# Filler matmuls in idle stretches of the tensor engine across three phases, and a later wait for the output stores in the expert phase

A Trainium2 kernel in raw Bass, reviewed for correctness before it was run.

## The reference

~~~python
import jax, jax.numpy as jnp
from jax import lax
import numpy as np
D_MODEL = 1024
BATCH = 1
SEQ = 2048
DEPTH = 1
CONV_CH = D_MODEL // 2
CONV_K = 3
N_HEADS = 8
HEAD_DIM = 64
ATTN_W = N_HEADS * HEAD_DIM
Q_BLOCK = 128
IN_WIDTH = 3 * CONV_CH + 3 * ATTN_W + 2 * D_MODEL
N_EXPERTS = 16
N_GROUPS = 4
EXPERTS_PER_GROUP = N_EXPERTS // N_GROUPS
TOP_K = 2
EXPERT_FF = 512
MOE_BLOCK = 128
LN_EPS = 1e-5
DN_ALPHA = (2 * DEPTH) ** 0.25
DN_BETA = (8 * DEPTH) ** -0.25
kernel_name = 'hybrid_conv_stickbreak_groupmoe_deepnorm_adaln'
def layer_norm(h, g, b):
    hf = h.astype(jnp.float32)
    mu = jnp.mean(hf, axis=-1, keepdims=True)
    var = jnp.mean(jnp.square(hf - mu), axis=-1, keepdims=True)
    y = (hf - mu) * lax.rsqrt(var + LN_EPS) * g.astype(jnp.float32) + b.astype(jnp.float32)
    return y.astype(h.dtype)
def causal_dwconv(h, w):
    S = h.shape[1]
    hp = jnp.pad(h, ((0, 0), (CONV_K - 1, 0), (0, 0)))
    out = w[CONV_K - 1] * h
    for j in range(CONV_K - 1):
        out = out + w[j] * hp[:, j:j + S]
    return out
def stick_breaking_attention(q, k, v):
    S = q.shape[2]
    scale = HEAD_DIM ** -0.5
    outs = []
    for i in range(S // Q_BLOCK):
        q0 = i * Q_BLOCK
        end = q0 + Q_BLOCK
        qb = q[:, :, q0:end]
        kb = k[:, :, :end]
        vb = v[:, :, :end]
        z = jnp.einsum('bhqd,bhkd->bhqk', qb, kb, preferred_element_type=jnp.float32) * scale
        t_idx = q0 + jnp.arange(Q_BLOCK)[:, None]
        s_idx = jnp.arange(end)[None, :]
        mask = s_idx < t_idx
        log1m = jnp.where(mask, jax.nn.log_sigmoid(-z), 0.0)
        between = lax.cumsum(log1m, axis=3, reverse=True) - log1m
        attn = jnp.where(mask, jnp.exp(jax.nn.log_sigmoid(z) + between), 0.0)
        outs.append(jnp.einsum('bhqk,bhkd->bhqd', attn.astype(vb.dtype), vb))
    return jnp.concatenate(outs, axis=2)
def token_mixer(u, w_in, w_conv, w_a, w_b, w_o):
    Bn, Sn, _ = u.shape
    proj = u @ w_in
    cuts = np.cumsum([CONV_CH, CONV_CH, CONV_CH, ATTN_W, ATTN_W, ATTN_W, D_MODEL])
    cb, cc, cx, q, k, v, ga, gb = jnp.split(proj, cuts, axis=-1)
    y_a = (cb * causal_dwconv(cc * cx, w_conv)) @ w_a
    heads = lambda t: t.reshape(Bn, Sn, N_HEADS, HEAD_DIM).transpose(0, 2, 1, 3)
    o = stick_breaking_attention(heads(q), heads(k), heads(v))
    y_b = o.transpose(0, 2, 1, 3).reshape(Bn, Sn, ATTN_W) @ w_b
    merged = jax.nn.sigmoid(ga) * y_a + jax.nn.sigmoid(gb) * y_b
    return merged @ w_o
def moe_ffn(u, w_router, b_router, w_gate, w_up, w_down):
    Bn, Sn, D = u.shape
    N = Bn * Sn
    xf = u.reshape(N, D)
    aff = jax.nn.sigmoid((xf @ w_router).astype(jnp.float32))
    sel = (aff + b_router.astype(jnp.float32)).reshape(N, N_GROUPS, EXPERTS_PER_GROUP)
    grp_score = lax.top_k(sel, TOP_K)[0].sum(-1)
    g_idx = jnp.argmax(grp_score, axis=-1)
    in_grp = jnp.take_along_axis(sel, g_idx[:, None, None], axis=1)[:, 0]
    _, local = lax.top_k(in_grp, TOP_K)
    e_idx = g_idx[:, None] * EXPERTS_PER_GROUP + local
    gates = jnp.take_along_axis(aff, e_idx, axis=1)
    gates = gates / jnp.sum(gates, axis=-1, keepdims=True)
    A = N * TOP_K
    flat_e = e_idx.reshape(A).astype(jnp.int32)
    flat_tok = jnp.repeat(jnp.arange(N, dtype=jnp.int32), TOP_K)
    flat_w = gates.reshape(A)
    order = jnp.argsort(flat_e)
    s_e = flat_e[order]
    s_tok = flat_tok[order]
    s_w = flat_w[order]
    counts = jnp.bincount(flat_e, length=N_EXPERTS)
    pad_counts = (counts + MOE_BLOCK - 1) // MOE_BLOCK * MOE_BLOCK
    pad_end = jnp.cumsum(pad_counts)
    pad_start = pad_end - pad_counts
    start = jnp.cumsum(counts) - counts
    dest = pad_start[s_e] + (jnp.arange(A, dtype=jnp.int32) - start[s_e])
    n_blocks = -(-A // MOE_BLOCK) + N_EXPERTS
    P = n_blocks * MOE_BLOCK
    row_tok = jnp.full((P,), N, dtype=jnp.int32).at[dest].set(s_tok)
    x_ext = jnp.concatenate([xf, jnp.zeros((1, D), xf.dtype)], axis=0)
    x_blocks = x_ext[row_tok].reshape(n_blocks, MOE_BLOCK, D)
    block_start = jnp.arange(n_blocks, dtype=jnp.int32) * MOE_BLOCK
    block_exp = jnp.clip(jnp.searchsorted(pad_end, block_start, side='right'), 0, N_EXPERTS - 1)
    def expert_block(args):
        xb, e = args
        h = jax.nn.silu(xb @ w_gate[e]) * (xb @ w_up[e])
        return h @ w_down[e]
    y_blocks = lax.map(expert_block, (x_blocks, block_exp))
    y_sorted = y_blocks.reshape(P, D)[dest]
    out = jax.ops.segment_sum(y_sorted.astype(jnp.float32) * s_w[:, None], s_tok, num_segments=N)
    return out.astype(u.dtype).reshape(Bn, Sn, D)
def setup_inputs(seed: int = 0) -> dict:
    key = jax.random.key(seed)
    ks = jax.random.split(key, 20)
    nrm = lambda k, shape: jax.random.normal(k, shape, jnp.float32)
    col_scale = jnp.concatenate([
        jnp.ones((2 * CONV_CH,), jnp.float32), jnp.full((CONV_CH,), DN_BETA, jnp.float32),
        jnp.ones((2 * ATTN_W,), jnp.float32), jnp.full((ATTN_W,), DN_BETA, jnp.float32),
        jnp.ones((2 * D_MODEL,), jnp.float32)])
    return {
        'x': nrm(ks[0], (BATCH, SEQ, D_MODEL)),
        'c': nrm(ks[1], (BATCH, D_MODEL)),
        'w_ada': nrm(ks[2], (DEPTH, D_MODEL, 6 * D_MODEL)) * D_MODEL ** -0.5,
        'b_ada': 0.02 * nrm(ks[3], (DEPTH, 6 * D_MODEL)),
        'w_in': nrm(ks[4], (DEPTH, D_MODEL, IN_WIDTH)) * D_MODEL ** -0.5 * col_scale,
        'w_conv': nrm(ks[5], (DEPTH, CONV_K, CONV_CH)) * CONV_K ** -0.5,
        'w_a': nrm(ks[6], (DEPTH, CONV_CH, D_MODEL)) * CONV_CH ** -0.5,
        'w_b': nrm(ks[7], (DEPTH, ATTN_W, D_MODEL)) * ATTN_W ** -0.5,
        'w_o': nrm(ks[8], (DEPTH, D_MODEL, D_MODEL)) * D_MODEL ** -0.5 * DN_BETA,
        'ln1_g': 1.0 + 0.02 * nrm(ks[9], (DEPTH, D_MODEL)),
        'ln1_b': 0.02 * nrm(ks[10], (DEPTH, D_MODEL)),
        'w_router': nrm(ks[11], (D_MODEL, N_EXPERTS)) * D_MODEL ** -0.5,
        'b_router': 0.01 * nrm(ks[12], (N_EXPERTS,)),
        'w_gate': nrm(ks[13], (DEPTH, N_EXPERTS, D_MODEL, EXPERT_FF)) * D_MODEL ** -0.5,
        'w_up': nrm(ks[14], (DEPTH, N_EXPERTS, D_MODEL, EXPERT_FF)) * D_MODEL ** -0.5,
        'w_down': nrm(ks[15], (DEPTH, N_EXPERTS, EXPERT_FF, D_MODEL)) * EXPERT_FF ** -0.5 * DN_BETA,
        'ln2_g': 1.0 + 0.02 * nrm(ks[16], (DEPTH, D_MODEL)),
        'ln2_b': 0.02 * nrm(ks[17], (DEPTH, D_MODEL)),
    }
def reference(x, c, w_ada, b_ada, w_in, w_conv, w_a, w_b, w_o, ln1_g, ln1_b,
              w_router, b_router, w_gate, w_up, w_down, ln2_g, ln2_b):
    for l in range(DEPTH):
        mod = jax.nn.silu(c) @ w_ada[l] + b_ada[l]
        sh1, sc1, g1, sh2, sc2, g2 = [m[:, None, :] for m in jnp.split(mod, 6, axis=-1)]
        u = x * (1.0 + sc1) + sh1
        mix = token_mixer(u, w_in[l], w_conv[l], w_a[l], w_b[l], w_o[l])
        x = layer_norm(DN_ALPHA * x + g1 * mix, ln1_g[l], ln1_b[l])
        u2 = x * (1.0 + sc2) + sh2
        ffn = moe_ffn(u2, w_router, b_router, w_gate[l], w_up[l], w_down[l])
        x = layer_norm(DN_ALPHA * x + g2 * ffn, ln2_g[l], ln2_b[l])
    return x
_drawn_inputs = setup_inputs
def setup_inputs(seed=0):
    import zlib
    import numpy as np
    out = dict(_drawn_inputs(seed))
    spreads = {}
    factors = {}
    for name, (base, spread) in spreads.items():
        noise = np.random.default_rng([zlib.crc32(name.encode()), seed]).standard_normal(out[name].shape)
        drawn = base * np.exp(spread * noise) if base else spread * noise
        out[name] = __import__('jax').numpy.asarray(drawn.astype(out[name].dtype))
    for name, factor in factors.items():
        out[name] = (out[name] * factor).astype(out[name].dtype)
    return out
~~~

## The kernel before

This version passed the check below.

Parts that the change does not touch are left out, as marked.

~~~python
from contextlib import ExitStack
import concourse.bass as bass
from concourse import mybir
F32 = mybir.dt.float32
F32R = mybir.dt.float32r
I32 = mybir.dt.int32
U32 = mybir.dt.uint32
ALU = mybir.AluOpType
ACT = mybir.ActivationFunctionType
AX = mybir.AxisListType
P = 128
NB = 512
D = 1024
S = 2048
KD = D // P
NT = S // P
TB = S // NB
CH = 512
HEADS = 8
HD = 64
AW = HEADS * HD
KC = CH // P
E = 16
G = 4
EG = E // G
FF = 512
KF = FF // P
CAP = S + P
BLOCKS = 2 * S // P + E
META = 3 * P * P
ROWS = BLOCKS + 6
EPS = 1e-5
ALPHA = 2.0 ** 0.25
BIG = 1e30
WQ, QW = 4, D // 4
CHUNKS, PIECE = KD + KF, 2
PIECES = CHUNKS // PIECE
LO_AHEAD = 4
SLOTS = 7
FIRST_MOD = 2 * D // NB
NJ = 6 * KD
FIRST_COLS = FIRST_MOD * NB // P
SH1, SC1, G1, SH2, SC2, G2 = (KD * i for i in range(6))
class Scope:
# ... lines 45 to 47 left out
    def sb(self, name, shape, dt=F32):
        return self.ctx.enter_context(self.nc.sbuf_tensor(f"{self.tag}_{name}", shape, dt))
    def ps(self, name, shape, dt=F32):
        return self.ctx.enter_context(self.nc.psum_tensor(f"{self.tag}_{name}", shape, dt))
    def sem(self, name):
        sem = self.nc.alloc_semaphore(f"{self.tag}_{name}")
# ... lines 54 to 57 left out
    used.clear()
    nc.all_engine_barrier()
def f32(ap):
    return ap.bitcast(F32)
def wait_apart(eng, mark, sem, value):
    eng.wait_ge(sem, value)
    eng.sem_inc(mark, 1)
def product(pe, out, pairs, first, last):
    for n, (a, b) in enumerate(pairs):
        mm = pe.matmul(out, a, b, start=first and n == 0, stop=last and n == len(pairs) - 1,
                       skip_group_check=True)
    return mm
def past(eng, sem, value):
    if value > 0:
        eng.wait_ge(sem, value)
def flat(stay, half):
    return stay[:, half]
def branch_raw(stay):
    return flat(stay, 0).rearrange("p (q n k w) -> p q n k w", q=WQ, n=2, k=KC)
def load_branch_w(sp, i, w_a, w_b, stay, w_in):
    q, n = divmod(i, 2)
    sp.dma_start(branch_raw(stay)[:, q, n], (w_a, w_b)[n].rearrange("l (k p) n -> (l p) k n", p=P)[
        :, :, q * QW:(q + 1) * QW]).then_inc(w_in[i], 16)
def load_conv(sp, tb, early, conv_t, conv_in):
    sp.dma_start(early[:].rearrange("p (k t) -> p k t", k=KC), conv_t.rearrange("(k p) t -> p k t", p=P)[
# ... lines 83 to 123 left out
def front(nc, used, keep, stage, xr, ring, ahead_of, x, c, w_ada, b_ada, w_conv, w_in, u, u_in, u_saved, qk_hi, qk_lo, v_tok, halves):
    ident, mod, conv_cols, csilu, one = (keep[n] for n in ("ident", "mod", "conv_cols", "csilu", "one"))
    VR = NJ + KD + 3 * KC
    MW = FIRST_MOD * NB
    QW, QKW = 3 * AW, 2 * AW
    QKT = QKW // P
    UNITS = QKT + NB // P
    AB, TR = 4, 4
    RS = 4
    MH, WH = MW // 2, QW // 2
    c_q = 3 * CH
    with ExitStack() as ctx:
# ... lines 136 to 166 left out
        def _(sp):
# ... lines 168 to 202 left out
            for n in range(TB * UNITS):
                tb, i = divmod(n, UNITS)
                sp.wait_ge(m["dve_out"], n + 1)
                sp.wait_ge(m["act_out"], n + 1)
                if i < QKT:
                    rows, cols = slice(i * P, (i + 1) * P), slice(tb * NB, (tb + 1) * NB)
                    sp.dma_start(qk_hi[rows, cols], stage[:, n % 2, 0:NB]).then_inc(stored[n % 2], 16)
                    sp.dma_start(qk_lo[rows, cols], stage[:, n % 2, NB:2 * NB]).then_inc(stored[n % 2], 16)
                else:
                    t = tb * (NB // P) + i - QKT
                    for half in range(2):
                        sp.dma_start(v_tok[t * P:(t + 1) * P, half * HEADS // 2:(half + 1) * HEADS // 2, :],
                                     stage[:, n % 2, half * NB:(half + 1) * NB].rearrange("p (h d) -> p h d", d=2 * HD)
                                     ).then_inc(stored[n % 2], 16)
                if n in FILL_AT:
                    load_fill(FILL_AT.index(n))
                if n - 2 in FILL_AT:
                    keep_fill(FILL_AT.index(n - 2))
                if n == TB * UNITS - 10:
                    sp.wait_ge(m["turned"], KD * TB)
                    for i in range(2):
                        sp.wait_ge(stored[i], 32 * UNITS)
                    ahead_of.load_k0(sp, 0, qk_hi, qk_lo)
                if n == TB * UNITS - 9:
# ... lines 227 to 401 left out
AHEAD = 2
GROUPS = [-(-(t + 1) // 4) for t in range(NT)]
GR_BEFORE = [sum(GROUPS[:t]) for t in range(NT + 1)]
NS = GR_BEFORE[NT]
PG = NT // 2
PAIR_GROUPS = [GROUPS[2 * g + 1] for g in range(PG)]
PG_BEFORE = [sum(PAIR_GROUPS[:g]) for g in range(PG + 1)]
NV = PG_BEFORE[PG]
CYCLE = ("cx", "cc", "gate", "cb", "gate", "gate", "gate")
UNITS_HEAD = 2 * len(CYCLE)
FILL_BASE, FILL_STEP = 3.0, 0.5
FRONT_FILL = UNITS_HEAD
FILL_AT = [10 + 2 * n for n in range(FRONT_FILL)]
# ... lines 415 to 422 left out
def mixer(nc, used, keep, first, w_in, w_ada, w_a, w_b, stay, early, ahead, u, u_in, u_saved, qk_hi, qk_lo, v_tok, halves, conv_t, gate_t, o_t,
          mod_rows):
    ident, mod, csilu, one, conv_cols = (keep[n] for n in ("ident", "mod", "csilu", "one", "conv_cols"))
    PAIR = 2 * P
    SCALE = HD ** -0.5
    ZB, TR, RING = 3, 2, 8
    U_FROM, U_COUNTS = 4, (16, 2 * KD * 16, 2 * KD * 16 + 16, 4 * KD * 16)
    FILL = fill_plan()
    ALL_UNITS = HEADS * UNITS_HEAD
    TB_UNITS = 2 * UNITS_HEAD
    KINDS = [CYCLE[n % len(CYCLE)] for n in range(ALL_UNITS)]
    ON_ACT = [k in ("cx", "gate") for k in KINDS]
# ... lines 435 to 456 left out
    with ExitStack() as ctx:
# ... lines 458 to 488 left out
        def _(sp):
# ... lines 490 to 592 left out
            store_o(HEADS * PG - 1)
            sp.wait_ge(m["row_out"], 1)
            sp.dma_start(mod_rows.rearrange("(r p) -> r p", p=P), mod_t[:]).then_inc(m["row_stored"], 16)
            sp.wait_ge(m["row_stored"], 16)
            for i in range(2):
                sp.wait_ge(o_stored[i], 16 * (HEADS * PG // 2))
                sp.wait_ge(g_stored[i], 16 * (KINDS.count("gate") // 2))
                sp.wait_ge(c_stored[i], 16 * (KINDS.count("cb") // 2))
        @block.gpsimd
        def _(pool):
# ... lines 603 to 609 left out
            def low_w(n):
                if FRONT_FILL <= n < TB_UNITS:
                    pool.wait_ge(m["w_hi_done"], n - FRONT_FILL + 1)
                    pool.tensor_tensor(w_lo[:, n % 2], raw[:, n % 2], f32(w_hi[:, n % 2]), ALU.subtract
                                       ).then_inc(m["w_lo_done"], 1)
# ... lines 615 to 630 left out
        def _(pe):
# ... lines 632 to 684 left out
            def fill(h, slot):
                for q in FILL[slot]:
# ... lines 687 to 689 left out
                    if k == 0:
# ... lines 691 to 695 left out
                        if n >= 2:
                            if ON_ACT[n - 2]:
                                pe.wait_ge(m["act_out"], outs(True, n - 1))
                            else:
                                pe.wait_ge(m["dve_out"], outs(False, n - 1))
                        if n % TB_UNITS == 0:
                            pe.wait_ge(u_in[tb % 2], U_COUNTS[tb])
# ... lines 703 to 719 left out
                        if t % 2 == 1 and r > 0:
                            values(h, t // 2, r - 1)
                        if t % 2 == 0 and r == 0 and t > 0:
                            values(h, t // 2 - 1, PAIR_GROUPS[t // 2 - 1] - 1)
                        ha, ta = ahead_of(h, t)
                        scores(ha, ta, ahead_banks(h, t, r))
                        fill(h, GR_BEFORE[t] + r)
                values(h, PG - 1, PAIR_GROUPS[PG - 1] - 1)
                sum_mod(h)
            pe.wait_ge(m["mod_step"], 2)
            pe.wait_ge(m["lo_done"], HEADS * NS)
            pe.transpose(p_t[0:NJ, 0, 0:P], mod[:], ident[:]).then_inc(m["row_turned"], 1)
        @block.scalar
        def _(act):
            def high_w(n):
                if FRONT_FILL <= n < TB_UNITS:
                    act.wait_ge(raw_in[n % 2], 16 * ((n - FRONT_FILL) // 2) + 16)
                    past(act, m["filled"], n - 1)
                    past(act, halves_kept[n % 2], 32 * ((n - FRONT_FILL) // 2))
                    act.activation(w_hi[:, n % 2], raw[:, n % 2], ACT.Copy).then_inc(m["w_hi_done"], 1)
            def sigmoids(h, t, banks):
                for c in banks:
                    n = GR_BEFORE[t] + c
                    a, b = c * NB, min((t + 1) * P, (c + 1) * NB)
                    act.wait_ge(m["z_done"], h * NS + n + 1)
# ... lines 745 to 762 left out
            def out_unit(n):
                if KINDS[n] == "cx":
                    act.wait_ge(m["filled"], n + 1)
                    past(act, m["dve_out"], outs(False, n))
                    act.activation(cx[:], acc[:, n % 2], ACT.Copy).then_inc(m["act_out"], 1)
                elif KINDS[n] == "gate":
                    i = kind_no("gate", n)
                    act.wait_ge(m["filled"], n + 1)
                    past(act, g_stored[i % 2], 16 * (i // 2))
                    act.activation(g_out[:, i % 2], acc[:, n % 2], ACT.Sigmoid).then_inc(m["act_out"], 1)
            for t in range(AHEAD):
                sigmoids(0, t, range(GROUPS[t]))
# ... lines 775 to 784 left out
        def _(dve):
# ... lines 786 to 811 left out
            def out_unit(n):
                j = place(n)[1]
                if KINDS[n] == "cc":
                    i = kind_no("cc", n)
                    dve.wait_ge(m["filled"], n + 1)
                    dve.wait_ge(m["act_out"], outs(True, n))
                    past(dve, m["conv_step"], 3 * i)
                    past(dve, m["carry_step"], 2 * i)
                    dve.tensor_copy(gated[:, 0:2], carry[:, j]).then_inc(m["carry_step"], 1)
                    dve.tensor_tensor(gated[:, 2:NB + 2], acc[:, n % 2], cx[:], ALU.mult).then_inc(m["dve_out"], 1)
                    dve.wait_ge(m["carry_step"], 2 * i + 1)
                    dve.wait_ge(m["dve_out"], outs(False, n + 1))
                    dve.tensor_copy(carry[:, j], gated[:, NB:NB + 2]).then_inc(m["carry_step"], 1)
                    past(dve, m["dve_out"], outs(False, n))
# ... lines 826 to 832 left out
                elif KINDS[n] == "cb":
# ... lines 834 to 836 left out
                    past(dve, c_stored[i % 2], 16 * (i // 2))
                    dve.tensor_tensor(c_out[:, i % 2], acc[:, n % 2], conv[:], ALU.mult).then_inc(m["dve_out"], 1)
            def add_mod(n):
                h, k = divmod(n, KD)
# ... lines 841 to 872 left out
            dve.wait_ge(m["row_turned"], 1)
            dve.tensor_copy(mod_t[:], p_t[0:NJ, 0, 0:P]).then_inc(m["row_out"], 1)
def load_rows(sp, t, early, m_t, a_in):
    sp.dma_start(early[:].rearrange("p (s k t) -> p s k t", s=2, k=KD)[:, t % 2], m_t.rearrange("(k p) t -> p k t", p=P)[
        :, :, t * P:(t + 1) * P]).then_inc(a_in[t % 2], 16)
def branch_outputs(nc, used, keep, stay, early, ahead, conv_t, o_t, gate_t, w_o, mod_rows, m_t):
    RB = 4
    with ExitStack() as ctx:
# ... lines 881 to 897 left out
        def _(sp):
# ... lines 899 to 901 left out
            def load_gates(tb, d):
                sp.wait_ge(m["prod_done"], 2 * (tb * KD + d) + 2)
                sp.dma_start(gates[:, d % RB], gate_v[d * P:(d + 1) * P, :, tb * NB:(tb + 1) * NB]
                             ).then_inc(g_in[d % RB], 16)
            def load_w_o(k):
                sp.wait_ge(m["w_lo_done"], k + 1)
# ... lines 908 to 910 left out
            for tb in range(TB):
                for d in range(KD):
# ... lines 913 to 923 left out
                    if tb == TB - 1 and d in (4, 5):
                        sp.wait_ge(m["b_lo_done"], 2 * TB)
                        for i in range(2):
                            sp.wait_ge(stored[i], 16 * (KD // 2 + 1))
                        load_rows(sp, d - 4, early, m_t, ahead["a"])
        @block.tensor
        def _(pe):
            def half(tb, par, d, n):
                q, cols = d * P // QW, slice(d * P % QW, d * P % QW + P)
                pe.wait_ge(m["w_lo_done"], 2 * q + n + 1)
                if n == 0:
                    pe.wait_ge(m["prod_done"], 2 * (tb * KD + d) + 2)
                if d == 0:
                    pe.wait_ge(m["b_lo_done"], 2 * tb + n + 1)
                for k in range(KC):
                    hi, lo = w_hi[:, q, n, k, cols], w_lo[:, q, n, k, cols]
                    mm = product(pe, acc[:, d % RB, n], ((hi, b_hi[:, par, n, k]), (hi, b_lo[:, par, n, k]),
                                                         (lo, b_hi[:, par, n, k])), k == 0, k == KC - 1)
                if n == 1:
                    mm.then_inc(m["pe_done"], 1)
            for n in range(2):
                for d in range(2):
                    half(0, 0, d, n)
            for d in range(2, KD):
                for n in range(2):
                    half(0, 0, d, n)
            for d in range(KD):
                for n in range(2):
                    half(1, 1, d, n)
            with pe.Fori(1, TB // 2) as i:
                for par in range(2):
                    for d in range(KD):
                        for n in range(2):
                            half(2 * i + par, par, d, n)
        @block.scalar
        def _(act):
            def high_w(i):
                q, n = divmod(i, 2)
                act.wait_ge(w_in[i], 16)
                act.activation(w_hi[:, q, n], w_raw[:, q, n], ACT.Copy).then_inc(m["w_hi_done"], 1)
            def high_b(tb, n):
                act.wait_ge(b_in[n], 16 * tb + 16)
                act.activation(b_hi[:, tb % 2, n], b_raw[n], ACT.Copy).then_inc(m["b_hi_done"], 1)
            def store(tb, d):
                act.wait_ge(m["sum_done"], tb * KD + d + 1)
                act.dma_start(m_t[d * P:(d + 1) * P, tb * NB:(tb + 1) * NB], prod[:, d % 2, 0]
                              ).then_inc(stored[d % 2], 16)
            high_w(0)
            high_b(0, 0)
# ... lines 973 to 982 left out
            for i in range(2):
                act.wait_ge(stored[i], 16 * (TB * KD // 2 + 1))
        @block.vector
        def _(dve):
            dve.sem_inc(m["prod_done"], 2 * RB)
            def low_w(i):
                q, n = divmod(i, 2)
                dve.wait_ge(m["w_hi_done"], i + 1)
                dve.tensor_tensor(w_lo[:, q, n], w_raw[:, q, n], f32(w_hi[:, q, n]), ALU.subtract
                                  ).then_inc(m["w_lo_done"], 1)
# ... lines 993 to 996 left out
            def gate(tb, d):
                dve.wait_ge(m["pe_done"], tb * KD + d + 1)
                dve.wait_ge(g_in[d % RB], 16 * (tb * (KD // RB) + d // RB + 1))
                dve.wait_ge(stored[d % 2], 16 * (tb * (KD // 2) + d // 2 + 1))
                for n in range(2):
                    dve.tensor_tensor(prod[:, d % 2, n], acc[:, d % RB, n], gates[:, d % RB, n], ALU.mult
                                      ).then_inc(m["prod_done"], 1)
            low_w(0)
            low_b(0, 0)
# ... lines 1006 to 1016 left out
        def _(pool):
# ... lines 1018 to 1023 left out
            for u in range(TB * KD):
                d = u % KD
                pool.wait_ge(m["prod_done"], 2 * u + 2 + 2 * RB)
                pool.tensor_tensor(prod[:, d % 2, 0], prod[:, d % 2, 0], prod[:, d % 2, 1], ALU.add
                                   ).then_inc(m["sum_done"], 1)
# ... lines 1029 to 1042 left out
def mix_norm_route(nc, used, keep, stay, early, ahead, wide, first, w_gate, w_up, w_down, m_t, x, mod_rows, ln1_g, ln1_b, w_router, b_router, acc, u2_rows, records):
    ident, table, block_row = (keep[n] for n in ("ident", "table", "block_row"))
    SETS = ((0, 4), (4, 8), (8, 12), (12, 14), (14, 16))
    LAST_OF = {b - 1: g for g, (_, b) in enumerate(SETS)}
    PUT_AT = {t: g for g, (a, b) in enumerate(SETS) for t in range(a, b)}
    LAST = NT - 1
    LATE_LOGITS = range(NT - 3)
    AR, UR = 3, 3
    CHOOSE_AT = {5: 0, 9: 1, 13: 2}
    RANK_AT = {7: 0, 11: 1, 15: 2}
    PLACE_AT = {7: 0, 11: 1, 14: 2}
    SCATTER_AT = {8: (0,), 9: (1,), 10: (2,), 11: (3,), 12: (4, 5), 13: (6, 7), 15: (10, 11, 12, 13, 14, 15)}
    SCATTER_LATE = {14: (8, 9)}
    with ExitStack() as ctx:
# ... lines 1057 to 1106 left out
        def _(sp):
# ... lines 1108 to 1122 left out
            for t in range(NT):
# ... lines 1124 to 1126 left out
                if t + 2 < NT:
                    sp.wait_ge(m["mix_used"], 2 * t + 2)
                    load_x(t + 2)
                if 0 <= t - 1 < PIECES:
# ... lines 1131 to 1135 left out
                sp.wait_ge(m["x1_done"], t + 1)
                sp.dma_start(acc[t * P:(t + 1) * P, :], x1t[:, t % 2]).then_inc(x1_stored[t % 2], 16)
            for i in range(2):
                sp.wait_ge(x1_stored[i], 16 * (NT // 2))
# ... lines 1140 to 1142 left out
        def _(pe):
# ... lines 1144 to 1166 left out
                    mm = pe.matmul(p_r[:, 0, j * E:(j + 1) * E], u2t[:, k], wr[:, k], start=k == 0, stop=k == KD - 1)
                mm.then_inc(m["logits_done"], 1)
            def rank(g):
                a, b = SETS[g]
                if g == 0:
                    pe.wait_ge(m["const_done"], 1)
                pe.wait_ge(m["chosen_done"], g + 1)
                past(pe, m["rank_used"], g)
                out = p_r[:, 1, 0:(b - a) * E]
                pe.matmul(out, tri[:], both[:, a:b].rearrange("p t e -> p (t e)"), start=True, stop=False)
                pe.matmul(out, ones[:], seen[:, a:b].rearrange("p t e -> p (t e)"), start=False, stop=True
                          ).then_inc(m["ranked"], 1)
            for k in range(KD):
                pe.wait_ge(m["w_lo_done"], k + 1)
                for t in range(2):
                    if k == 0:
                        pe.wait_ge(m["a_lo_done"], t + 1)
                    mix(t, k)
            for t in range(2, NT):
                pe.wait_ge(m["a_lo_done"], t + 1)
                pe.wait_ge(m["mix_used"], 2 * t - 2)
                for k in range(KD):
                    mix(t, k)
                    if k == 1 and t - 3 in LATE_LOGITS:
                        logits(t - 3)
# ... lines 1192 to 1196 left out
                        logits(t - 2)
            turn(LAST - 1)
            logits(LAST - 1)
            rank(3)
            turn(LAST)
            logits(LAST)
            rank(4)
            pe.wait_ge(m["aff_done"], len(SETS))
            pe.matmul(p_r[:, 0, 0:E], ones[:], seen[:, NT], start=True, stop=True).then_inc(m["ranked"], 1)
            pe.wait_ge(m["rows_known"], 1)
            pe.wait_ge(m["u2t_done"], NT)
            pe.transpose(p_t[0:1, 0, 0:P], row[:], ident[:]).then_inc(m["rows_turned"], 1)
        @block.scalar
        def _(act):
            def high(t):
                act.wait_ge(a_in[t % 2], 16 * (t // 2) + 16)
                past(act, m["mix_done"], t - AR + 1)
                act.activation(a_hi[:, t % AR], a_raw[:, t % 2], ACT.Copy).then_inc(m["a_hi_done"], 1)
            def high_w(k):
                act.wait_ge(ahead["w_scaled"], k + 1)
                act.activation(w_hi[:, k], w_raw[:, k], ACT.Copy).then_inc(m["w_hi_done"], 1)
            high(0)
            high_w(0)
            high(1)
            for k in range(1, KD):
# ... lines 1222 to 1256 left out
            for k in range(KD):
                if k % PIECE == 0:
                    act.wait_ge(ahead["piece"][k // PIECE], 32)
                act.activation(w_hi[:, k], gu_raw[:, k], ACT.Copy).then_inc(m["gu_hi_done"], 1)
        @block.gpsimd
        def _(pool):
# ... lines 1263 to 1336 left out
        def _(dve):
            def low(t):
                dve.wait_ge(m["a_hi_done"], t + 1)
                dve.tensor_tensor(a_lo[:, t % AR], a_raw[:, t % 2], f32(a_hi[:, t % AR]), ALU.subtract
                                  ).then_inc(m["a_lo_done"], 1)
            def low_w(k):
                dve.wait_ge(m["w_hi_done"], k + 1)
                dve.tensor_tensor(w_lo[:, k], w_raw[:, k], f32(w_hi[:, k]), ALU.subtract).then_inc(m["w_lo_done"], 1)
            low(0)
            low_w(0)
# ... lines 1347 to 1356 left out
            def norm(t):
# ... lines 1358 to 1361 left out
                for n in range(2):
                    w = slice(n * NB, (n + 1) * NB)
                    dve.scalar_tensor_tensor(out=y[:, w], in0=xt[:, t % 2, w], scalar=ALPHA, in1=p_mix[:, t % 2, n],
                                             op0=ALU.mult, op1=ALU.add).then_inc(m["mix_used"], 1)
                for n in range(2):
                    dve.wait_ge(m["mix_used"], 2 * t + n + 1)
                    dve.bn_stats(stats[:, n], y[:, n * NB:(n + 1) * NB]).then_inc(m["stats_done"], 1)
                dve.wait_ge(m["stats_done"], 2 * t + 2)
# ... lines 1370 to 1491 left out
            for k in range(LO_AHEAD):
                dve.wait_ge(m["gu_hi_done"], k + 1)
                dve.tensor_tensor(w_lo[:, k], gu_raw[:, k], f32(w_hi[:, k]), ALU.subtract).then_inc(m["gu_lo_done"], 1)
def experts_and_norm(nc, used, keep, stay, early, ahead, wide, first, w_gate, w_up, w_down, mod_rows, ln2_g, ln2_b, u2_rows, records, acc, out):
    ident, table, block_row, marks = keep["ident"], keep["table"], keep["block_row"], keep["marks"]
    with ExitStack() as ctx:
# ... lines 1498 to 1506 left out
        ln_g, ln_b = s.sb("ln_g", [P, D]), s.sb("ln_b", [P, D])
        row_in, row_out, last_in, row_mid = (flat(stay, 1)[:, (KF + i) * D:(KF + i + 1) * D] for i in range(4))
        shifted = s.sb("shifted", [P, SLOTS - 1, 2], U32)
        stats, mv, var, rstd = s.sb("stats", [P, 2, 2, 6]), s.sb("mv", [P, 2, 2]), s.sb("var", [P, 2]), s.sb("rstd", [P, 2])
        minus_half = s.sb("minus_half", [P, 1])
        p_gu, p_y = s.ps("p_gu", [P, 2, FF]), s.ps("p_y", [P, 2, NB])
        p_x, p_h = s.ps("p_x", [P, 2, NB]), s.ps("p_h", [P, 2, NB])
        names = ("gu_hi_done", "gu_lo_done", "dn_hi_done", "dn_lo_done", "dn_ready", "zeros_set", "x_turned", "x_hi_done", "x_lo_done", "gu_used", "dn_used",
                 "silu_done", "h_done", "h_turned", "h_hi_done", "h_lo_done", "y_out", "y_added", "y_free",
                 "record_ready", "record_step", "const_in", "last_done", "last_summed", "last_added", "half_set",
                 "row_in", "row_stats", "row_mv", "row_var", "row_rstd", "centered", "scaled", "normed", "out_free", "out_stored",
                 "last_row_in", "last_stats", "last_mv", "last_var", "last_rstd", "last_centered", "last_scaled", "last_normed",
                 "last_stored")
        m = {n: s.sem(n) for n in names}
        m["x_in"], m["record_in"] = ahead["x_in"], ahead["record_in"]
        out_rows = out.rearrange("b t d -> (b t) d")
        piece_in = ahead["piece"]
        block = ctx.enter_context(nc.Block())
        def span(eng, e):
            first = eng.value_load(table[0:1, 0, bass.ds(e, 1)], min_val=0, max_val=BLOCKS)
            end = eng.value_load(table[0:1, 1, bass.ds(e, 1)], min_val=0, max_val=BLOCKS)
            return first, end
        def chunk(c):
            if c < KD:
                return tuple(w[:, c].rearrange("p g f -> p (g f)") for w in (gu_raw, gu_hi, gu_lo))
# ... lines 1532 to 1555 left out
        def _(pool):
# ... lines 1557 to 1559 left out
            def record_known(n):
                wait_apart(pool, marks["pool"], m["record_in"], n * 16 + 16)
            def shift_records(n):
                pool.tensor_copy(shifted[:], record[:, 1:SLOTS]).then_inc(m["record_step"], 1)
                wait_apart(pool, marks["pool"], m["record_step"], n + 1)
                pool.tensor_copy(record[:, 0:SLOTS - 1], shifted[:]).then_inc(m["record_ready"], 1)
                wait_apart(pool, marks["pool"], m["record_ready"], n + 1)
            def at(slot):
                return bass.IndirectOffsetOnAxis(ap=record[:, slot, 0:1], axis=0)
# ... lines 1569 to 1571 left out
            def add_rows(slot, done):
                pool.indirect_dma_start(out=acc, out_offset=at(slot), in_=y[:], in_offset=None, compute_op=ALU.add).then_inc(done, 16)
            def gather_rows(slot, to, done):
                pool.indirect_dma_start(out=to, out_offset=None, in_=acc, in_offset=at(slot)).then_inc(done, 16)
            def store_rows(slot, rows, done):
                pool.indirect_dma_start(out=out_rows, out_offset=at(slot), in_=rows, in_offset=None, bounds_check=S - 1,
                                        oob_is_err=False).then_inc(done, 16)
            def load_clear(n):
                past(pool, m["centered"], n)
                pool.dma_start(row_in, acc[S:S + P, :]).then_inc(m["row_in"], 16)
            def deviation(n):
                wait_apart(pool, marks["pool"], m["row_mv"], n)
                pool.tensor_scalar(var[:, 0:1], mv[:, 0, 1:2], EPS / ALPHA ** 2, None, ALU.add).then_inc(m["row_var"], 1)
                wait_apart(pool, marks["pool"], m["row_var"], n)
                pool.tensor_tensor(rstd[:, 0:1], var[:, 0:1], minus_half[:], ALU.pow).then_inc(m["row_rstd"], 1)
            pool.memset(h[:], 0.0).then_inc(m["zeros_set"], 1)
            pool.memset(minus_half[:], -0.5).then_inc(m["half_set"], 1)
            pool.wait_ge(m["half_set"], 1)
            load_clear(0)
            pool.sem_inc(m["out_free"], 3)
            wait_apart(pool, marks["pool"], m["x_in"], 16)
            shift_records(0)
            for n in (1, 2, 3):
                load_record(n)
                record_known(n)
                wait_apart(pool, marks["pool"], m["x_turned"], n)
                gather_x(n)
                if n == 1:
                    pool.memset(f32(dn_hi[:]), 0.0).then_inc(m["dn_ready"], 1)
                    pool.memset(f32(dn_lo[:]), 0.0).then_inc(m["dn_ready"], 1)
                wait_apart(pool, marks["pool"], m["x_in"], 16 * n + 16)
                if n > 1:
                    wait_apart(pool, marks["pool"], m["y_out"], 2 * n - 2)
                shift_records(n)
                if n > 1:
                    deviation(n - 1)
                    load_clear(n - 1)
            load_record(4)
            total = pool.value_load(table[0:1, 1, E - 1:E], min_val=2 * S // P, max_val=BLOCKS)
            def block_rows(b, stored=True):
                wait_apart(pool, marks["pool"], m["y_out"], b * 2 + 6)
                add_rows(2, m["y_added"])
                deviation(b + 3)
                wait_apart(pool, marks["pool"], m["y_added"], b * 16 + 16)
                pool.sem_inc(m["y_free"], 1)
                wait_apart(pool, marks["pool"], m["centered"], b + 3)
                gather_rows(2, row_in, m["row_in"])
                record_known(b + 4)
                wait_apart(pool, marks["pool"], m["x_turned"], b + 4)
                gather_x(b + 4)
                wait_apart(pool, marks["pool"], m["row_in"], b * 16 + 64)
                shift_records(b + 4)
                if stored:
                    wait_apart(pool, marks["pool"], m["normed"], b + 3)
                    store_rows(0, row_out, m["out_stored"])
                wait_apart(pool, marks["pool"], m["x_in"], b * 16 + 80)
                load_record(b + 5)
                if stored:
                    wait_apart(pool, marks["pool"], m["out_stored"], b * 16)
                pool.sem_inc(m["out_free"], 1)
            block_rows(0, False)
            with pool.Fori(0, total - 3) as c:
                block_rows(c + 1)
            wait_apart(pool, marks["pool"], m["y_out"], total * 2 + 2)
            add_rows(2, m["last_added"])
            deviation(total + 1)
            pool.wait_ge(m["last_added"], 16)
            wait_apart(pool, marks["pool"], m["centered"], total + 1)
            gather_rows(2, row_in, m["row_in"])
            gather_rows(3, last_in, m["last_row_in"])
            wait_apart(pool, marks["pool"], m["normed"], total + 1)
            store_rows(1, row_out, m["last_stored"])
            deviation(total + 2)
            pool.wait_ge(m["last_mv"], 1)
            pool.tensor_scalar(var[:, 1:2], mv[:, 1, 1:2], EPS / ALPHA ** 2, None, ALU.add).then_inc(m["last_var"], 1)
            pool.wait_ge(m["last_var"], 1)
            pool.tensor_tensor(rstd[:, 1:2], var[:, 1:2], minus_half[:], ALU.pow).then_inc(m["last_rstd"], 1)
            pool.wait_ge(m["last_stored"], 16)
            pool.sem_inc(m["out_free"], 1)
            wait_apart(pool, marks["pool"], m["normed"], total + 2)
            store_rows(2, row_out, m["last_stored"])
            pool.wait_ge(m["last_stored"], 32)
            pool.wait_ge(m["last_normed"], 1)
            store_rows(3, row_mid, m["last_stored"])
            pool.wait_ge(m["last_stored"], 48)
        @block.tensor
        def _(pe):
            pe.sem_inc(m["gu_used"], KD)
            def turn_x(b):
                pe.wait_ge(m["x_in"], 16 * b + 16)
                for k in range(KD):
                    mm = pe.transpose(p_x[:, k // 4, k % 4 * P:(k % 4 + 1) * P], x_raw[:, k * P:(k + 1) * P], ident[:])
                mm.then_inc(m["x_turned"], 1)
            def down(b):
                pe.wait_ge(m["dn_ready"], b + 2)
                pe.wait_ge(m["y_out"], 2 * b + 2)
                for k in range(KF):
# ... lines 1669 to 1674 left out
            turn_x(0)
            pe.wait_ge(m["zeros_set"], 1)
            for i in range(2):
                for j in range(2):
# ... lines 1679 to 1703 left out
            total = pe.value_load(table[0:1, 1, E - 1:E], min_val=0, max_val=BLOCKS)
            pe.wait_ge(m["dn_ready"], total + 2)
            pe.wait_ge(m["y_out"], 2 * total + 2)
            for n in range(2):
                w = slice(n * NB, (n + 1) * NB)
                for k in range(KF):
                    if n == 0:
                        pe.wait_ge(m["h_lo_done"], 2 * total + (k // 2 + 1))
                    mm = product(pe, p_y[:, n], ((h_hi[:, k], dn_hi[:, k, w]), (h_hi[:, k], dn_lo[:, k, w]),
                                                 (h_lo[:, k], dn_hi[:, k, w])), k == 0, k == KF - 1)
                mm.then_inc(m["dn_used"], KF // 2)
        @block.scalar
        def _(act):
# ... lines 1717 to 1722 left out
            def split_gu(e, done):
                for c in range(KD):
# ... lines 1725 to 1727 left out
                    act.wait_ge(m["gu_used"], done * KD + (c + 1))
                    act.activation(hi, raw, ACT.Copy).then_inc(m["gu_hi_done"], 1)
            def split_dn(e, b):
                for c in range(KF):
# ... lines 1732 to 1751 left out
            def scale_rows(n):
                act.wait_ge(m["row_rstd"], n + 1)
                act.wait_ge(m["centered"], n + 1)
                act.wait_ge(m["out_free"], n + 1)
                act.activation(row_out, row_mid, ACT.Copy, scale=rstd[:, 0:1]).then_inc(m["scaled"], 1)
            def body(b, e, first):
                high_h(b)
# ... lines 1759 to 1778 left out
            act.wait_ge(m["last_centered"], 1)
            act.activation(row_mid, last_in, ACT.Copy, scale=rstd[:, 1:2]).then_inc(m["last_scaled"], 1)
        @block.vector
        def _(dve):
# ... lines 1783 to 1785 left out
            def split_gu(e, done, chunks=range(KD)):
                for c in chunks:
                    raw, hi, lo = chunk(c)
                    dve.wait_ge(m["gu_hi_done"], e * KD + (c + 1))
                    dve.tensor_tensor(lo, raw, f32(hi), ALU.subtract).then_inc(m["gu_lo_done"], 1)
            def split_dn(e):
# ... lines 1792 to 1821 left out
            def center_rows(n):
                dve.wait_ge(m["row_in"], n * 16 + 16)
                for i in range(2):
                    dve.bn_stats(stats[:, 0, i], row_in[:, i * NB:(i + 1) * NB]).then_inc(m["row_stats"], 1)
                wait_apart(dve, marks["dve"], m["row_stats"], 2 * n + 2)
                dve.bn_aggr(mv[:, 0], stats[:, 0].rearrange("p a b -> p (a b)")).then_inc(m["row_mv"], 1)
                dve.wait_ge(m["row_mv"], n + 1)
# ... lines 1829 to 1883 left out
def hybrid_layer(nc, x, c, w_ada, b_ada, w_in, w_conv, w_a, w_b, w_o, ln1_g, ln1_b, w_router, b_router, w_gate, w_up,
                 w_down, ln2_g, ln2_b, out):
    def scratch(name, shape):
        return nc.dram_tensor(name, shape, F32, kind="Internal").ap()
# ... lines 1888 to 1894 left out
    records = nc.dram_tensor("records", [META, 2], U32, kind="Internal").ap()
# ... lines 1896 to 1930 left out
_INS = ["x", "c", "w_ada", "b_ada", "w_in", "w_conv", "w_a", "w_b", "w_o", "ln1_g", "ln1_b", "w_router", "b_router",
        "w_gate", "w_up", "w_down", "ln2_g", "ln2_b"]
def kernel(**inputs):
# ... lines 1934 to 1938 left out
    for name in _INS:
        a = np.ascontiguousarray(inputs[name])
        arrays[f"in_{name}"] = a
        args.append(nc.dram_tensor(f"in_{name}", a.shape, mybir.dt.from_np(a.dtype), kind="ExternalInput").ap())
    out = nc.dram_tensor("out", (1, S, D), F32, kind="ExternalOutput").ap()
# ... lines 1944 to 1947 left out
~~~

## The change

The change keeps the tensor engine's clock warm by issuing extra matmuls, through a new helper `busy`, at the start or end of the mixer, branch and routing phases. They write PSUM banks whose contents are already consumed or about to be restarted. In the expert phase, the wait for a block's output store moves from the end of that block to the next block, after its `add_rows` is issued, so the store's latency is hidden. `out_stored` is primed with three small stores of zeros so that one formula covers every block, and it also takes over the tail stores from `last_stored`.

~~~diff
--- before.py
+++ after.py
@@ -66,8 +66,11 @@
     for n, (a, b) in enumerate(pairs):
         mm = pe.matmul(out, a, b, start=first and n == 0, stop=last and n == len(pairs) - 1,
                        skip_group_check=True)
     return mm
+def busy(pe, out, a, b, count):
+    for _ in range(count):
+        pe.matmul(out, a, b, start=True, stop=True, skip_group_check=True)
 def past(eng, sem, value):
     if value > 0:
         eng.wait_ge(sem, value)
 def flat(stay, half):
@@ -728,8 +731,11 @@
                 sum_mod(h)
             pe.wait_ge(m["mod_step"], 2)
             pe.wait_ge(m["lo_done"], HEADS * NS)
             pe.transpose(p_t[0:NJ, 0, 0:P], mod[:], ident[:]).then_inc(m["row_turned"], 1)
+            pe.wait_ge(m["act_out"], outs(True, ALL_UNITS))
+            pe.wait_ge(m["dve_out"], outs(False, ALL_UNITS))
+            busy(pe, acc[:, 0], w_hi[:, 0, 0], w_hi[:, 0, 0:4].rearrange("p k n -> p (k n)"), 12)
         @block.scalar
         def _(act):
             def high_w(n):
                 if FRONT_FILL <= n < TB_UNITS:
@@ -940,8 +946,10 @@
                     mm = product(pe, acc[:, d % RB, n], ((hi, b_hi[:, par, n, k]), (hi, b_lo[:, par, n, k]),
                                                          (lo, b_hi[:, par, n, k])), k == 0, k == KC - 1)
                 if n == 1:
                     mm.then_inc(m["pe_done"], 1)
+            pe.wait_ge(m["w_hi_done"], 1)
+            busy(pe, acc[:, 0, 0, 0:QW], w_hi[:, 0, 0, 0, 0:P], w_hi[:, 0, 0, 0], 16)
             for n in range(2):
                 for d in range(2):
                     half(0, 0, d, n)
             for d in range(2, KD):
@@ -954,8 +962,10 @@
                 for par in range(2):
                     for d in range(KD):
                         for n in range(2):
                             half(2 * i + par, par, d, n)
+            pe.wait_ge(m["prod_done"], 2 * RB + 2 * (TB * KD - 3))
+            busy(pe, acc[:, 0, 0], w_hi[:, 0, 0, 0, 0:P], b_hi[:, 1, 0, 0], 18)
         @block.scalar
         def _(act):
             def high_w(i):
                 q, n = divmod(i, 2)
@@ -1175,8 +1185,10 @@
                 out = p_r[:, 1, 0:(b - a) * E]
                 pe.matmul(out, tri[:], both[:, a:b].rearrange("p t e -> p (t e)"), start=True, stop=False)
                 pe.matmul(out, ones[:], seen[:, a:b].rearrange("p t e -> p (t e)"), start=False, stop=True
                           ).then_inc(m["ranked"], 1)
+            pe.wait_ge(m["a_hi_done"], 1)
+            busy(pe, p_mix[:, 1, 1], a_hi[:, 0, 0], a_hi[:, 0, 0:NB // P].rearrange("p k t -> p (k t)"), 8)
             for k in range(KD):
                 pe.wait_ge(m["w_lo_done"], k + 1)
                 for t in range(2):
                     if k == 0:
@@ -1205,8 +1217,11 @@
             pe.matmul(p_r[:, 0, 0:E], ones[:], seen[:, NT], start=True, stop=True).then_inc(m["ranked"], 1)
             pe.wait_ge(m["rows_known"], 1)
             pe.wait_ge(m["u2t_done"], NT)
             pe.transpose(p_t[0:1, 0, 0:P], row[:], ident[:]).then_inc(m["rows_turned"], 1)
+            pe.wait_ge(m["gu_hi_done"], 1)
+            pe.wait_ge(m["mix_used"], 2 * NT)
+            busy(pe, p_mix[:, 0, 0], w_hi[:, 0, 0:P], w_hi[:, 0, 0:NB], 50)
         @block.scalar
         def _(act):
             def high(t):
                 act.wait_ge(a_in[t % 2], 16 * (t // 2) + 16)
@@ -1515,9 +1530,9 @@
                  "silu_done", "h_done", "h_turned", "h_hi_done", "h_lo_done", "y_out", "y_added", "y_free",
                  "record_ready", "record_step", "const_in", "last_done", "last_summed", "last_added", "half_set",
                  "row_in", "row_stats", "row_mv", "row_var", "row_rstd", "centered", "scaled", "normed", "out_free", "out_stored",
                  "last_row_in", "last_stats", "last_mv", "last_var", "last_rstd", "last_centered", "last_scaled", "last_normed",
-                 "last_stored")
+                 )
         m = {n: s.sem(n) for n in names}
         m["x_in"], m["record_in"] = ahead["x_in"], ahead["record_in"]
         out_rows = out.rearrange("b t d -> (b t) d")
         piece_in = ahead["piece"]
@@ -1587,9 +1602,12 @@
             pool.memset(h[:], 0.0).then_inc(m["zeros_set"], 1)
             pool.memset(minus_half[:], -0.5).then_inc(m["half_set"], 1)
             pool.wait_ge(m["half_set"], 1)
             load_clear(0)
-            pool.sem_inc(m["out_free"], 3)
+            pool.sem_inc(m["out_free"], 2)
+            pool.wait_ge(m["zeros_set"], 1)
+            for _ in range(3):
+                pool.dma_start(acc[S:S + P, 0:FF], h[:]).then_inc(m["out_stored"], 16)
             wait_apart(pool, marks["pool"], m["x_in"], 16)
             shift_records(0)
             for n in (1, 2, 3):
                 load_record(n)
@@ -1610,8 +1628,10 @@
             total = pool.value_load(table[0:1, 1, E - 1:E], min_val=2 * S // P, max_val=BLOCKS)
             def block_rows(b, stored=True):
                 wait_apart(pool, marks["pool"], m["y_out"], b * 2 + 6)
                 add_rows(2, m["y_added"])
+                wait_apart(pool, marks["pool"], m["out_stored"], b * 16 + 32)
+                pool.sem_inc(m["out_free"], 1)
                 deviation(b + 3)
                 wait_apart(pool, marks["pool"], m["y_added"], b * 16 + 16)
                 pool.sem_inc(m["y_free"], 1)
                 wait_apart(pool, marks["pool"], m["centered"], b + 3)
@@ -1625,36 +1645,35 @@
                     wait_apart(pool, marks["pool"], m["normed"], b + 3)
                     store_rows(0, row_out, m["out_stored"])
                 wait_apart(pool, marks["pool"], m["x_in"], b * 16 + 80)
                 load_record(b + 5)
-                if stored:
-                    wait_apart(pool, marks["pool"], m["out_stored"], b * 16)
-                pool.sem_inc(m["out_free"], 1)
             block_rows(0, False)
             with pool.Fori(0, total - 3) as c:
                 block_rows(c + 1)
             wait_apart(pool, marks["pool"], m["y_out"], total * 2 + 2)
             add_rows(2, m["last_added"])
+            wait_apart(pool, marks["pool"], m["out_stored"], total * 16)
+            pool.sem_inc(m["out_free"], 1)
             deviation(total + 1)
             pool.wait_ge(m["last_added"], 16)
             wait_apart(pool, marks["pool"], m["centered"], total + 1)
             gather_rows(2, row_in, m["row_in"])
             gather_rows(3, last_in, m["last_row_in"])
             wait_apart(pool, marks["pool"], m["normed"], total + 1)
-            store_rows(1, row_out, m["last_stored"])
+            store_rows(1, row_out, m["out_stored"])
             deviation(total + 2)
             pool.wait_ge(m["last_mv"], 1)
             pool.tensor_scalar(var[:, 1:2], mv[:, 1, 1:2], EPS / ALPHA ** 2, None, ALU.add).then_inc(m["last_var"], 1)
             pool.wait_ge(m["last_var"], 1)
             pool.tensor_tensor(rstd[:, 1:2], var[:, 1:2], minus_half[:], ALU.pow).then_inc(m["last_rstd"], 1)
-            pool.wait_ge(m["last_stored"], 16)
+            wait_apart(pool, marks["pool"], m["out_stored"], total * 16 + 16)
             pool.sem_inc(m["out_free"], 1)
             wait_apart(pool, marks["pool"], m["normed"], total + 2)
-            store_rows(2, row_out, m["last_stored"])
-            pool.wait_ge(m["last_stored"], 32)
+            store_rows(2, row_out, m["out_stored"])
+            wait_apart(pool, marks["pool"], m["out_stored"], total * 16 + 32)
             pool.wait_ge(m["last_normed"], 1)
-            store_rows(3, row_mid, m["last_stored"])
-            pool.wait_ge(m["last_stored"], 48)
+            store_rows(3, row_mid, m["out_stored"])
+            wait_apart(pool, marks["pool"], m["out_stored"], total * 16 + 48)
         @block.tensor
         def _(pe):
             pe.sem_inc(m["gu_used"], KD)
             def turn_x(b):
~~~

## The check

The check is the build for the chip, then a run in the instruction-level simulator with its race detector on. The run must end, and the outputs must be finite and agree with the reference within bounds. The ways it can end:

A. it passes
B. a data race: two accesses to the same memory (SBUF, PSUM or DRAM) that nothing orders, a PSUM bank conflict among them
C. a semaphore race: a wait that different increments can meet, or an increment or clear that is not ordered with a wait and can change what the wait sees
D. deadlock or hang: instructions wait on each other for ever, whether the build finds the cycle, the simulator stops, or the run times out
E. NaN or inf turns up in an output or on the way
F. wrong values: finite, but they differ from the reference by more than the check allows
G. a read of memory that was never written or still holds another tile's data, or an access out of bounds
H. the build refuses the kernel: no space, an operand or instruction that the hardware rules do not allow, or a check of the builder such as low-precision accumulation
I. the chip stops the program with an error

## The review, before the run

**Filler matmuls**

- Mixer end: `acc[:, 0]` is rewritten only after `act_out` and `dve_out` reach the counts for `ALL_UNITS`, so every reader is done. The operands are [128,128] and [128,512], and PE has already waited for that weight slot. Safe, provided no late prefetch reuses `w_hi`; those lines are not shown.
- Branch start: `w_hi_done` ≥ 1 covers `w_hi[:, 0, 0]`. The output is 256 wide and so is the moving operand. The next writer is PE itself, with `start`.
- Branch end: slot 0 is last used by unit 28 of 32, whose second product brings `prod_done` to 8 + 2·29 = 66. The wait is 8 + 2·(32−3) = 66. Exact.
- Routing start: `a_hi_done` ≥ 1 covers `a_hi[:, 0]`. ACT rewrites that slot only after `mix_done`, which a later PE instruction raises.
- Routing end: `mix_used` ≥ 32 frees all of `p_mix`, and `gu_hi_done` ≥ 1 covers `w_hi[:, 0]`.
- `busy` increments nothing, so its last reads rely on the barrier between phases. Existing code already relies on that barrier to carry `w_lo` and `w_hi` into the expert phase.
- The operands are finite, so no NaN is expected.

**`out_free` and `out_stored` counts**

- Block b runs `scale_rows(b+2)`, which needs `out_free` ≥ b+3. Two initial increments plus b+1 from the blocks give b+3.
- At block b the issued stores are 3 primes plus b−1 real ones for b ≥ 1, or 16b+32. The wait is `b * 16 + 32`.
- After the loop there are 3 + (total−3) = total stores, and the wait is `total * 16`. The tail waits +16, +32 and +48 match its three stores.
- The increment precedes `deviation(b + 3)`, which ACT also needs, so there is no cycle.
- Store b is known complete before store b+1 is issued, so rows written twice in `out` stay ordered.
- `last_stored` has no remaining visible use.

**The priming stores (least trusted)**

`load_clear(0)` issues `pool.dma_start(row_in, acc[S:S + P, :])` and nothing on Pool waits for it before the primes. Pool then waits only on `zeros_set`, its own memset, and issues three times `pool.dma_start(acc[S:S + P, 0:FF], h[:])`.

1. The first prime writes 128 × 512 elements that the load may still be reading. No semaphore lies between them.
2. The three primes write the same DRAM bytes with no wait between them. The values are all zero, but a race detector judges ordering, not values.
3. `load_clear(1)` and `load_clear(2)` read those rows again before any wait on `out_stored`. The first such wait is in `block_rows(0)`, after `add_rows(2, ...)`.
4. The primes read `h` in SBUF. The vector engine's first real write of `h` is ordered after PE's transposes, but only Pool waits on `out_stored`. That wait follows `y_out` ≥ 6, which itself needs block 0's `h`. So no wait on `out_stored` orders the DMA read of `h` before that write.

Sharing the Pool queue does not repair item 2. The Trainium skill's page "DMA: Bandwidth & Descriptors" says DMAs on one engine and queue may overlap, and that only a completion semaphore orders them.

The same place has a semaphore weakness. Block 0 waits for 32 while the three primes add 48, so by `out_stored` alone partial increments of all three primes could meet it. Elsewhere the kernel splits semaphores per slot (`stored[n % 2]`, `g_in[d % RB]`) and avoids this. That wait comes later in the run than the memory conflicts, so the data race should be reported first.

The version survives if the detector treats one DMA queue as first-in first-out and finds the `h` read ordered through a later gather. No shown line establishes either.

A fix would wait for `row_in` before the first prime and for each prime before the next, or use an ordered private target.

Chances: A 0.32, B 0.46, C 0.14, D 0.02, E 0.01, F 0.01, G 0.02, H 0.02, I 0.00.

Forecast: B.

## The result

The version failed with a data race.

~~~text
RaceCondition: Single-core race (core 0)
WRITE(acc) without proper synchronization with prior op WRITE(acc) that updates moe_out_stored to 16, but this WRITE only waited on moe_out_stored >= 0. Both are SDMA packets (numbered per (queue, engine) ring, over the whole run, in the order their producers registered them): prior is packets on SWDGE queue 0 (qPoolDynamic) engines 0,1,2,3,4,5,6,7,8,9,10,11,12,13,14,15 (#38 on engine 0); current is packets on SWDGE queue 0 (qPoolDynamic) engines 0,1,2,3,4,5,6,7,8,9,10,11,12,13,14,15 (#39 on engine 0): same ring (engine 0), but no packet from #38 up to (not including) #39 carries DMB or WB, an [cut]
Prior Instruction I-19135 :  PL DMACopy wait:S[moe_zeros_set]>=1 out=[dt.float32@acc_set+2097152:[[1024, 128], [1, 512]]] in=[dt.float32@moe_h_set:[[512, 128], [1, 512]]] queue=qPoolDynamic mode=Copy oob_is_err=True cce_op=AluOpType.bypass single_packet=False ant_dge_precooked=False  update:S[moe_out_stored]+=16
Current Instruction I-19136 :  PL DMACopy out=[dt.float32@acc_set+2097152:[[1024, 128], [1, 512]]] in=[dt.float32@moe_h_set:[[512, 128], [1, 512]]] queue=qPoolDynamic mode=Copy oob_is_err=True cce_op=AluOpType.bypass single_packet=False ant_dge_precooked=False  update:S[moe_out_stored]+=16
~~~

## The repair

A later version passed the same check. Against the failing version:

~~~diff
--- before.py
+++ after.py
@@ -1598,21 +1598,20 @@
                 wait_apart(pool, marks["pool"], m["row_mv"], n)
                 pool.tensor_scalar(var[:, 0:1], mv[:, 0, 1:2], EPS / ALPHA ** 2, None, ALU.add).then_inc(m["row_var"], 1)
                 wait_apart(pool, marks["pool"], m["row_var"], n)
                 pool.tensor_tensor(rstd[:, 0:1], var[:, 0:1], minus_half[:], ALU.pow).then_inc(m["row_rstd"], 1)
             pool.memset(h[:], 0.0).then_inc(m["zeros_set"], 1)
             pool.memset(minus_half[:], -0.5).then_inc(m["half_set"], 1)
             pool.wait_ge(m["half_set"], 1)
             load_clear(0)
             pool.sem_inc(m["out_free"], 2)
-            pool.wait_ge(m["zeros_set"], 1)
-            for _ in range(3):
-                pool.dma_start(acc[S:S + P, 0:FF], h[:]).then_inc(m["out_stored"], 16)
+            for i in range(3):
+                pool.dma_start(y_last[:, i * P:(i + 1) * P], acc[S:S + P, i * P:(i + 1) * P]).then_inc(m["out_stored"], 16)
             wait_apart(pool, marks["pool"], m["x_in"], 16)
             shift_records(0)
             for n in (1, 2, 3):
                 load_record(n)
                 record_known(n)
                 wait_apart(pool, marks["pool"], m["x_turned"], n)
                 gather_x(n)
                 if n == 1:
                     pool.memset(f32(dn_hi[:]), 0.0).then_inc(m["dn_ready"], 1)
~~~

## Why

The fault is the priming of `out_stored` on the Pool queue:

`pool.wait_ge(m["zeros_set"], 1)`
`for _ in range(3):`
`pool.dma_start(acc[S:S + P, 0:FF], h[:]).then_inc(m["out_stored"], 16)`

All three trips name the same destination. Its start is S·D = 2048·1024 = 2097152 elements into `acc`, with 128 rows of pitch 1024 and 512 columns. That is the tool's `acc_set+2097152:[[1024, 128], [1, 512]]`, printed for both instructions.

The tool's pair is the first and second trip. I-19135 carries `wait:S[moe_zeros_set]>=1`, the wait placed just before the loop, and raises `moe_out_stored` to 16. I-19136 carries no wait. A second write ordered by this semaphore would have needed `moe_out_stored` at 16 first, so the tool says it "only waited on moe_out_stored >= 0". The `zeros_set` wait orders only the memset of `h` with the DMAs that read it.

Both DMAs are on `qPoolDynamic`, on the same 16 engines, as packets #38 and #39 on engine 0. The detector does not take one ring as an order between two writes. It reports that no packet from #38 up to (not including) #39 "carries DMB or WB". The third trip repeats the pattern against the second, but the report printed names only this pair. That both write zeros does not matter to the detector, which checks ordering.

The repair replaces the body with `pool.dma_start(y_last[:, i * P:(i + 1) * P], acc[S:S + P, i * P:(i + 1) * P])`. The destinations are columns 0–127, 128–255 and 256–383 of `y_last`, so no two primes write the same bytes. `acc` is now only read there, as `load_clear` already reads those rows in the version that passed. Each prime still adds 16, so the total stays 48 and every `out_stored` wait keeps its arithmetic.

This is a cure, not a silencing: the overlapping writes are gone. The same lines also remove the primes' writes beside the reads of `load_clear(1)` and `load_clear(2)`, and the DMA reads of `h`. Dropping `pool.wait_ge(m["zeros_set"], 1)` is only a consequence, because the primes no longer read `h`.

The repair leaves the `busy` matmuls, the moved `out_free` increment and the move from `last_stored` to `out_stored` alone. They passed unchanged, and the report names none of them, though the moved wait is the reason the primes exist. Putting `out_stored` waits of 16 and 32 between the primes would order the named pair too (not run).

The evidence does not settle whether the other doubtful pairs in the failing version would have been reported next. The definition and later uses of `y_last` are in lines left out. That its reuse, and the later `add_rows` into `acc`, are ordered with the primes rests on the passing run.

## On a chip

The missing order is real: the Trainium skill's page "DMA: Bandwidth & Descriptors" says an earlier write on the same engine and queue need not have landed when a later one completes. The pair the tool names writes the same zeros from `h`, so either order leaves the same bytes and that pair alone should do no harm. What the primes could do to neighbouring reads of those rows, or with a rewritten `h`, is not shown by any run.

## The review in hindsight

The forecast was right, and the deciding step was item 2: "The three primes write the same DRAM bytes with no wait between them. The values are all zero, but a race detector judges ordering, not values." The tool named exactly that kind of pair. The review also refused the shared Pool queue as an excuse, and the tool's remark about the missing barrier on the same ring bears that out.

Two side points were weaker. Item 1 was put first and said the prime may overwrite bytes "that the load may still be reading". The page it cites says that, within one queue of one engine, an earlier descriptor has finished reading when a later one completes, and the report names two writes, not that load. The review did not separate a read followed by a write from two writes. No line printed shows whether both DMAs put each row on the same engine, but the report came only at the second prime: the first prime, issued after that load, was not reported against it, so item 1 is not borne out.

The "semaphore weakness", three primes against a wait for 32, helped put 0.14 on C. The repair keeps three increments of 16 and the same wait, and it passed. At block 0 no earlier store of `row_out` exists to protect, and block 1 waits for 48, which needs all three primes, though neither fact would excuse a wait that different increments can meet.

## What to carry to other kernels

When dummy DMAs are issued only to prime a semaphore, check their destinations like those of any other DMA: several to one address with nothing between them race, even on one queue and even with equal data; a completion wait between them orders them. Giving each its own destination bytes and only reading shared memory removes that conflict; check still that later writers of the source and later users of the destinations are ordered after the DMAs. A wait on the producer of the source, such as `zeros_set`, orders nothing among the DMAs themselves.
